# A change to a kernel

A Trainium2 kernel in Tile. Each change is traced through the code before it is run; then its result is given, and at the end why.

## The inputs

From the reference program:

~~~python
D_MODEL = 1024
BATCH = 1
SEQ = 512
DEPTH = 2
HEAD_DIM = 64
N_HEADS = D_MODEL // HEAD_DIM
BRANCH_WIDTH = N_HEADS * HEAD_DIM
N_MIXERS = 2
DILATED_PAIRS = ((128, 1), (512, 4), (2048, 16))
N_DIL_GROUPS = len(DILATED_PAIRS)
T5_BUCKETS = 32
T5_MAX_DISTANCE = 1024
GRID_W = 64
NA_ROWS = 8
NA_COLS = 16
NA_COL_BLOCK = 16
NA_SLAB = NA_COL_BLOCK + NA_COLS
RMS_EPS = 1e-6
NEG_INF = -1e30
N_A_LAYERS = (DEPTH + N_MIXERS - 1) // N_MIXERS
N_B_LAYERS = DEPTH // N_MIXERS
A_IN_COLS = N_DIL_GROUPS * 3 * BRANCH_WIDTH + BRANCH_WIDTH
B_IN_COLS = 4 * BRANCH_WIDTH
kernel_name = "hybrid_dilated_neighbourhood_encoder"
_drawn_inputs = setup_inputs
def setup_inputs(seed: int = 0) -> dict:
    key = jax.random.key(seed)
    ks = jax.random.split(key, 13)
    f32 = jnp.float32
    x = jax.random.normal(ks[0], (BATCH, SEQ, D_MODEL), f32)
    norm_gain = 1.0 + 0.02 * jax.random.normal(ks[1], (DEPTH, D_MODEL), f32)
    a_w_in = jax.random.normal(ks[2], (N_A_LAYERS, D_MODEL, A_IN_COLS), f32) * D_MODEL ** -0.5
    a_w_out = jax.random.normal(ks[3], (N_A_LAYERS, BRANCH_WIDTH, D_MODEL), f32) * BRANCH_WIDTH ** -0.5
    a_q_gain = 1.0 + 0.02 * jax.random.normal(ks[4], (N_A_LAYERS, N_DIL_GROUPS, HEAD_DIM), f32)
    a_k_gain = 1.0 + 0.02 * jax.random.normal(ks[5], (N_A_LAYERS, N_DIL_GROUPS, HEAD_DIM), f32)
    t5_bias = 0.1 * jax.random.normal(ks[6], (N_DIL_GROUPS * N_HEADS, T5_BUCKETS), f32)
    b_w_in = jax.random.normal(ks[7], (N_B_LAYERS, D_MODEL, B_IN_COLS), f32) * D_MODEL ** -0.5
    b_w_out = jax.random.normal(ks[8], (N_B_LAYERS, BRANCH_WIDTH, D_MODEL), f32) * BRANCH_WIDTH ** -0.5
    b_q_gain = 1.0 + 0.02 * jax.random.normal(ks[9], (N_B_LAYERS, HEAD_DIM), f32)
    b_k_gain = 1.0 + 0.02 * jax.random.normal(ks[10], (N_B_LAYERS, HEAD_DIM), f32)
    b_rpb = 0.1 * jax.random.normal(ks[11], (N_B_LAYERS, N_HEADS, 2 * NA_ROWS - 1, 2 * NA_COLS - 1), f32)
    return {"x": x, "norm_gain": norm_gain, "a_w_in": a_w_in, "a_w_out": a_w_out,
            "a_q_gain": a_q_gain, "a_k_gain": a_k_gain, "t5_bias": t5_bias,
            "b_w_in": b_w_in, "b_w_out": b_w_out, "b_q_gain": b_q_gain,
            "b_k_gain": b_k_gain, "b_rpb": b_rpb}
def setup_inputs(seed=0):
    import zlib
    import numpy as np
    out = dict(_drawn_inputs(seed))
    spreads = {}
    factors = {'norm_gain': 8.0,
     'a_q_gain': 8.0,
     'a_k_gain': 8.0,
     't5_bias': 8.0,
     'b_q_gain': 8.0,
     'b_k_gain': 8.0,
     'b_rpb': 7.248}
    for name, (base, spread) in spreads.items():
        noise = np.random.default_rng([zlib.crc32(name.encode()), seed]).standard_normal(out[name].shape)
        drawn = base * np.exp(spread * noise) if base else spread * noise
        out[name] = __import__('jax').numpy.asarray(drawn.astype(out[name].dtype))
    for name, factor in factors.items():
        out[name] = (out[name] * factor).astype(out[name].dtype)
    return out
~~~

## The kernel

This version passes the check below. Parts that the changes do not touch are left out, as marked.

~~~python
import math
from contextlib import ExitStack
from functools import partial
from itertools import chain, cycle, islice
import numpy as np
import concourse.bass as bass
import concourse.tile as tile
from concourse import mybir
from concourse.masks import make_identity
from concourse._compat import with_exitstack
F32 = mybir.dt.float32
F32R = mybir.dt.float32r
# ... lines 13 to 16 left out
PSUM = bass.MemoryType.PSUM
DRAM = bass.MemoryType.DRAM
P = 128
S = 512
D = 1024
DH = 64
NHC = 8
KT = 8
EPS = 1e-6
SCALE = DH ** -0.5
BIG = 1e30
EXT = S + 64
# ... lines 29 to 31 left out
PB = 4
# ... lines 33 to 52 left out
):
# ... lines 54 to 58 left out
    wk = ctx.enter_context(tc.tile_pool(name="wk", bufs=2))
    ps_acc = ctx.enter_context(tc.tile_pool(name="ps_acc", bufs=4, space=PSUM))
    ps_side = ctx.enter_context(tc.tile_pool(name="ps_side", bufs=4, space=PSUM))
    dr = ctx.enter_context(tc.tile_pool(name="dr", bufs=1, space=DRAM))
    def sb(t, off, dims):
        return bass.AP(t.tensor, t.offset + off, [t.ap[0]] + dims)
    mid_rc = lambda t: sb(t, 64, [[128, 3], [1, 8], [8, 16]])
    edge_rc = lambda t: sb(t, 0, [[448, 2], [1, 8], [8, 8]])
    mid_q = lambda t: sb(t, 0, [[128, 3], [16, 8], [1, 16]])
    edge_q = lambda t: sb(t, 384, [[64, 2], [8, 8], [1, 8]])
    mid_o = lambda t: sb(t, 64, [[128, 3], [16, 8], [1, 16]])
    edge_o = lambda t: sb(t, 0, [[448, 2], [8, 8], [1, 8]])
# ... lines 71 to 74 left out
    def bank(name):
        return ps_side.tile([P, 512], F32, tag="side", name=name)
# ... lines 77 to 80 left out
    one = cp.tile([P, 1], F32, name="one")
# ... lines 82 to 87 left out
    y_d = dr.tile([P, NHC, S], F32, name="y_d")
# ... lines 89 to 99 left out
        for _ in range(3):
# ... lines 101 to 108 left out
    turn, pool = [0], [[2, 5]]
# ... lines 110 to 118 left out
    class Raw:
        def __init__(self, off, cols):
            self.off, self.cols, self.first, self.last, self.tile = off, cols, None, None, None
        def used(self, at):
            self.first = at if self.first is None else min(self.first, at)
            self.last = at if self.last is None else max(self.last, at)
    class Plan:
        def __init__(self):
            self.jobs, self.raws, self.sums = [], [], {}
        def raw(self, off, cols=1024):
            self.raws.append(Raw(off, cols))
            return self.raws[-1]
        def use(self, raw, n):
            step = 384 if n == 384 else 512
            for c in range(0, raw.cols, step):
                raw.used(len(self.jobs))
                self.jobs.append((raw, c, step, min(n, step)))
        def plain(self, off, n, ks):
            per = 1024 // n
            for k in range(0, ks, per):
                m = min(per, ks - k)
                self.use(self.raw(off + k * n, m * n), n)
        def sum(self, at, dst, a, b, eng):
            for raw in (dst, a, b):
                raw.used(at)
            self.sums.setdefault(at, []).append(lambda: eng.tensor_add(home(dst), a.tile, b.tile))
        def add(self, at, dst, off):
            dst.used(at)
            src = lambda: w[:, off : off + dst.cols]
            self.sums.setdefault(at, []).append(
                lambda: nc.gpsimd.dma_start(dst.tile, src(), accum_op=ALU.add)
            )
        def mixed(self, hc):
            b, j = hc * A_HC, len(self.jobs)
            b11, b21, b12, b22 = ([self.raw(b + 2048 * n + 1024 * i) for i in range(2)] for n in range(4))
# ... lines 154 to 167 stand in the diff
                due = max(0, raw.first - (0 if raw.off is None else ahead(raw)))
                if len(free) == SLOTS:
                    due = max(due, free.pop(0) + 1)
                assert due <= raw.first, (due, raw.first)
                free.append(raw.last)
                free.sort()
                at.setdefault(due, []).append(raw)
            return at
# ... lines 176 to 179 left out
    for hc in range(1, NHC):
        plan.mixed(hc)
    plan.plain((NHC - 1) * A_HC + 1024 * KT, 128, KT)
    plan.plain((NHC - 1) * A_HC + 1152 * KT, 128, KT)
    mixed_jobs = len(plan.jobs)
    def outs(b):
# ... lines 186 to 188 left out
    outs(A_OUT)
    for hc in range(NHC):
        plan.plain(B_IN + hc * B_HC, 384, KT)
        plan.plain(B_IN + hc * B_HC + 384 * KT, 128, KT)
    outs(B_OUT)
    def lead(raw):
        return 4 if raw.first < start_jobs else 12 if raw.first < mixed_jobs else 6
# ... lines 196 to 200 left out
    def load(raw):
# ... lines 202 to 204 left out
        dst, src = raw.tile[:, : raw.cols], w[:, raw.off : raw.off + raw.cols]
        if not begun:
            nc.sync.dma_start(dst[:, :512], src[:, :512])
            begun.append(load_x(1, 2))
            dst, src = dst[:, 512:], src[:, 512:]
# ... lines 210 to 214 left out
        for at, (raw, c, step, n) in enumerate(plan.jobs):
# ... lines 216 to 228 left out
    clock = [0.0]
    stamp = {("qk", -1): 0, ("w", -1): 0}
    stamp |= {("yb", -i, "y"): 0 for i in (1, 2, 3)}
    def matmul(o, l, r, share=1, **kw):
        cols = max(r.free_size() / 2.4, l.free_size() / 1.2)
        clock[0] += (cols if r.dtype == F32R else r.free_size() * 4 / 2.4 * l.free_size() / P) / share
        nc.tensor.matmul(o, l, r, **kw)
    def transpose(o, i):
        clock[0] += 109
        nc.tensor.transpose(o, i, ident)
# ... lines 239 to 242 left out
    def mm3_heads(os, lh, ll, rh, rl, last):
        for n, (l, r) in enumerate(((lh, rh), (lh, rl), (ll, rh))):
            for hd in range(2):
                hs = slice(64 * hd, 64 * hd + 64)
                matmul(os[hd], l(hs), r(hs), share=2, start=(n == 0), stop=(last and n == 2))
    timers = []
    def later_on(delay, job):
        timers.append((clock[0] + delay, job))
        timers.sort(key=lambda t: t[0])
# ... lines 252 to 258 left out
    def product(acc, stat, open_, evac, guard=None):
        if open_:
            acc += [ps_acc.tile([P, 512], F32, tag="acc", name="acc") for _ in range(2)]
# ... lines 262 to 273 left out
        acc = {i: ps_acc.tile([P, 512], F32, tag="acc", name="acc") for i in range(4)}
# ... lines 275 to 289 left out
    def project_t(acc):
        acc.append(ps_acc.tile([P, 512], F32, tag="acc", name="acc"))
# ... lines 292 to 295 left out
    def squares(v, ss, i, ns, on_act=True):
# ... lines 297 to 301 left out
        nc.vector.tensor_reduce(
            ss[:, i * ns : (i + 1) * ns], sq.rearrange("p (a b) -> p a b", b=64), axis=AX.X, op=ALU.add
        )
    later = []
    def head_norm(raw, ss, ns, held):
        rs = wk.tile([P, 32], F32, tag="rs", name="rs")
        rsqrt(nc.vector, rs[:, : 4 * ns], ss[:, : 4 * ns], 4 * ns, 1.0 / DH)
        def scale():
            for i in range(4):
# ... lines 311 to 313 left out
                if held:
                    tc.keep_in_program_order(m)
        if held:
            later.append(scale)
        else:
            scale()
    def transpose4(raw, c):
        tp = bank("tp")
# ... lines 322 to 335 stand in the diff
        pa = bank("pa")
        for t in range(4):
            matmul(pa[:, P * t : P * t + P], rs_n[:, t : t + 1].to_broadcast([P, P]), ident, start=True, stop=True)
# ... lines 339 to 341 left out
    pq = wk.tile([P, 4096], F32, tag="pt", name="pt", bufs=1)
    x_all = pq.rearrange("p (k t) -> p k t", k=KT)
    def load_x(k0, k1):
        nc.sync.dma_start(x_all[:, k0:k1, :], xt[:, k0:k1, :])
# ... lines 346 to 355 left out
    busy = bank("busy")
    for _ in range(9):
# ... lines 358 to 363 left out
    for i, (a, b) in enumerate(((0, 3), (1, 4), (2, 5), (6, 7))):
# ... lines 365 to 387 left out
    def mix():
        x11, x12, x21, x22 = (x_all[:, k : k + KH, t : t + H] for t in (0, H) for k in (0, KH))
        t = wk.tile([P, 2, KH, H], F32, tag="tr", name="mixed", bufs=1)
        a, b = t[:, 0], t[:, 1]
        def put(n, src, eng):
            nc.scalar.copy(mix_h[:, n], src)
            eng.tensor_sub(mix_l[:, n], src, mix_h[:, n].bitcast(F32))
# ... lines 395 to 410 left out
        oh = wk.tile([32, 896], F32, tag="k12", name="oh", bufs=1)
# ... lines 412 to 432 left out
    st = {}
    rk = wk.tile([P, 4096], F32, tag="rawk", name="rawk", bufs=1)
    def part(n, cols=512):
# ... lines 436 to 444 left out
        return wk.tile([P, 4, 512], F32, tag="rawq", name="rawq", bufs=1)
    def sums():
        return wk.tile([P, 32], F32, tag="ss", name="ss")
    def project_qk(n, ns, key, hc, guard, first=False, **kw):
        box = []
        def evac(i, acc):
            if not box:
                box.append(raw_q() if key == "rawq" else part(0) if key == "rawk" else raw_b(hc, n))
                box.append(sums())
            raw, ss = box
            dst, src = raw[:, i, :], acc[:, :n]
            if first:
                nc.scalar.copy(dst, src)
                return
            nc.scalar.activation(dst, src, AF.Copy, scale=rs_n[:, i : i + 1])
            squares(raw[:, i, : ns * 64], ss, i, ns, key != "raw")
        tile_of = lambda hn: lambda k, i: hn[:, k, P * i : P * (i + 1)]
        yield from project(tile_of(hn_h), tile_of(hn_l), n, evac, guard, **kw)
        raw, ss = box
        if first:
            st["first"] = raw, ss
            stamp["first",] = clock[0]
            return
        normed(raw, ss, ns, key, hc)
    def normed(raw, ss, ns, key, hc):
        head_norm(raw, ss, ns, key == "raw")
        st[key, hc] = raw
        stamp[key, hc] = clock[0]
    def first_out():
        raw, ss = st.pop("first")
# ... lines 475 to 478 left out
        normed(raw, ss, 8, "rawq", 0)
    def gate_a(hc):
        acc = []
# ... lines 482 to 488 stand in the diff
        acc = []
# ... lines 490 to 497 stand in the diff
        if hc == 0:
            yield from project_qk(512, 8, "rawq", hc, None, first=True, need="na")
            yield from project_qk(512, 4, "rawk", hc, ("rs", "a"), after=renorm)
            yield ("mix",)
            return
        kv, a, b, c, box = part(hc), [], [], [], [sums(), sums()]
        hn = lambda k0, t0: lambda k: (t[:, k0 + k, t0 : t0 + H] for t in (hn_h, hn_l))
        mixed = lambda n: lambda k: (t[:, n, k, :] for t in (mix_h, mix_l))
        def keep(i, acc):
            nc.scalar.copy(kv[:, 2 + i, :], acc)
        def put11(i, acc):
            nc.scalar.copy(kv[:, i, :], acc)
# ... lines 510 to 525 left out
            t = kv[:, 2 + i, :]
            nc.vector.tensor_add(t, t, acc)
            squares(t[:, :256], box[0], 2 + i, 4)
# ... lines 529 to 534 stand in the diff
        yield from product(b, mixed(1), True, put_u)
# ... lines 536 to 552 stand in the diff
            tp = transpose4(raw, g * P)
            nc.scalar.activation(k12[:, g, :], tp, AF.Copy, scale=gk[:, g + 1 : g + 2])
# ... lines 555 to 573 stand in the diff
            yield
        stamp["q", hc] = 0
        st["q", hc] = q0h, q0l, q12, k0h, k0l
    def v_a(hc):
        yield "wait", ("vt", hc), 2500
        vt = st.pop(("vt", hc))
        tp = bank("tp")
        for i in range(4):
            transpose(tp[:, i * P : (i + 1) * P], vt[:, i * P : (i + 1) * P])
        st["v0"] = wk.tile([P, 2, 4, P], F32, tag="k12", name="v0", bufs=1)[:, 0]
        nc.scalar.copy(st["v0"], tp.rearrange("p (i c) -> p i c", i=4))
        yield
    def put_k(parts, g):
        for dh, _, src in parts:
            nc.scalar.activation(dh, src, AF.Copy, scale=gk[:, g : g + 1])
        for dh, dl, src in parts:
# ... lines 590 to 600 stand in the diff
        stamp["gate", hc] = clock[0]
    def silu(gt, eg):
        for c in range(0, S, S // 2):
            g, e = gt[:, c : c + S // 2], eg[:, c : c + S // 2]
            i = nc.vector.scalar_tensor_tensor(g, e, 1.0, g, op0=ALU.add, op1=ALU.mult)
            tc.keep_in_program_order(i)
            yield
# ... lines 608 to 650 stand in the diff
        stamp["ya", hc, "y"] = 0
    def bias_a(hc):
        e0 = wk.tile([P, 2, 256], F32, tag="e0", name="e0", bufs=1)
        e12 = wk.tile([P, 4, 224], F32, tag="e12", name="e12", bufs=1)
        for hd in range(2):
            h = 2 * hc + hd
            nc.sync.dma_start(
                e0[:, hd, :],
                bass.AP(l0_d.tensor, l0_d.offset + h * 1600 + 127, [[400, 4], [-4, 32], [1, 256]]),
            )
            for g in range(2):
                nc.sync.dma_start(
                    e12[:, 2 * hd + g, :],
                    bass.AP(l12_d.tensor, l12_d.offset + h * 512 + 256 * g + 31, [[0, 4], [-1, 32], [1, 224]]),
                )
        return e0, e12
    def bias_b(hc):
        e = wk.tile([P, 2, 384], F32, tag="k12" if hc % 2 else "e12", name="eb", bufs=1)
        for hd in range(2):
# ... lines 670 to 674 left out
            for i, st in enumerate((120, 56)):
# ... lines 676 to 680 left out
    class turner:
        def __init__(self, run):
            self.run, self.left = run, 4
            self.t = wk.tile([P, 2048], F32, tag="tr", name="tr", bufs=1)
        def put(self, src, n, off):
            dst = sb(self.t, off, [[32, n // P], [self.run, 4], [1, 32]])
            nc.vector.transpose(dst, src[:, :n].rearrange("p (i b k) -> p i b k", b=4, k=32))
        def send(self, dst, wait, pace, key=None):
            run = self.run
            d = dr.tile([4, P, run], F32, tag="td", name="td", bufs=2)
            place = dst.rearrange("p (a x) -> p a x", a=4)
            def write(b):
                tc.keep_in_program_order(nc.sync.dma_start(d[b], self.t[:, b * run : b * run + run]))
            def read(b):
                src = d[b].rearrange("(a k) x -> k a x", a=4)
                tc.keep_in_program_order(nc.sync.dma_start(place[32 * b : 32 * b + 32], src))
                self.left -= 1
                if key and not self.left:
                    stamp[key] = clock[0]
# ... lines 700 to 724 stand in the diff
                cs, n = (64, 192) if t == 0 else (0, 192) if t == 3 else (0, 256)
                tiles.append((t, [bank("log") for _ in range(2)], cs, n))
            for t, lgs, cs, n in tiles:
                ks = slice(P * t + cs, P * t + cs + n)
                qs = slice(P * t, P * t + P)
                mm3_heads(
                    [lg[:, cs : cs + n] for lg in lgs],
                    lambda hs: q0h[hs, qs], lambda hs: q0l[hs, qs],
                    lambda hs: k0h[hs, ks], lambda hs: k0l[hs, ks], False,
                )
# ... lines 735 to 747 stand in the diff
                            )
            return [
                (hd, t, *minima(hd, t, lgs[hd], cs, n)) for t, lgs, cs, n in tiles for hd in range(2)
            ]
        def minima(hd, t, lg, cs, n):
# ... lines 753 to 761 stand in the diff
                in1=e0[:, hd, cs : cs + n],
                scale=1.0,
                scalar=3.0e38,
                op0=ALU.add,
                op1=ALU.min,
                accum_out=mn[:, 0:1],
            )
            v = lambda t_: t_[:, 256:512].rearrange("p (g c) -> p g c", g=2)
            nc.vector.tensor_tensor_reduce(
                out=v(pr),
# ... lines 772 to 774 left out
                scalar=mn[:, 0:1],
                op0=ALU.add,
                op1=ALU.min,
                accum_out=mn[:, 1:2],
            )
            return pr, pr[:, cs:512], mn
# ... lines 781 to 847 stand in the diff
                    exponents(row, mn)
                    normalise(row, mn)
                yield 4000
                for hd, t, pr, _, _ in held:
                    turn_p(hd, t, pr)
                    yield
# ... lines 854 to 861 stand in the diff
        def pump(until=None):
            while True:
                tick()
                if until is not None and until in stamp:
                    return
                if wait[0] is not None:
                    key, delay = wait[0]
                    if key not in stamp:
                        assert until is None, (key, until)
                        return
                    due[0] = max(due[0], stamp[key] + delay)
                    wait[0] = None
                if until is None and clock[0] < due[0]:
                    return
                v = next(side, "end")
                if v == "end":
                    assert until is None or until in stamp, until
                    return
                if isinstance(v, tuple):
                    wait[0] = v[1:]
                else:
                    due[0] = clock[0] + (next(gap[0]) if v is None else v)
# ... lines 884 to 888 left out
    def out_product(key, sink):
        acc = {}
        def step(k, tiles):
            h, l = next(wsteps)
            for i, f in enumerate(tiles):
                c = slice(P * i, P * i + P)
                mm3(acc[f], h[:, c], l[:, c], st["y_h"][:, k, :], st["y_l"][:, k, :], k == 0, k == KT - 1)
                if k == KT - 1:
                    sink(f, acc[f])
                yield
        for f in range(4):
            acc[f] = ps_acc.tile([P, 512], F32, tag="acc", name="acc")
# ... lines 901 to 912 left out
        acc[7] = ps_acc.tile([P, 512], F32, tag="acc", name="acc")
# ... lines 914 to 939 left out
    def main_b(hc):
        yield from project_qk(384, 4, "raw", hc, ("qk", hc - 1) if hc else ("rs", "b"))
        acc = []
# ... lines 943 to 945 left out
        gt = wk.tile([P, S], F32, name="gt", **third)
# ... lines 947 to 953 left out
    def side_b(hc):
        if hc >= 2 and far(hc - 2):
            yield "wait", ("raw", hc), 1500
# ... lines 957 to 961 left out
        yield "wait", ("raw", hc), 12000 if hc < NHC - 1 else 11000
        raw = st.pop(("raw", hc))
        e = st.pop(("e", hc))
        qh = wk.tile([P, 512], F32R, tag="q0h", name="qh", bufs=1)
        ql = wk.tile([P, 512], F32R, tag="q0l", name="ql", bufs=1)
        kh = wk.tile([P, EXT], F32R, tag="k0h", name="kh", bufs=1)[:, :S]
        kl = wk.tile([P, EXT], F32R, tag="k0l", name="kl", bufs=1)[:, :S]
        tp = transpose4(raw, 0)
        for src, dst in ((mid_rc(tp), mid_q(qh)), (edge_rc(tp), edge_q(qh))):
            nc.scalar.copy(dst, src)
        for src, h, l in (
            (mid_rc(tp), mid_q(qh), mid_q(ql)),
            (edge_rc(tp), edge_q(qh), edge_q(ql)),
        ):
            nc.vector.tensor_sub(l, src, h.bitcast(F32))
        yield 2500 if hc < NHC - 1 else 2000
        tp = transpose4(raw, P)
# ... lines 979 to 981 left out
        pt, turners = pq[:, 2048 * (hc % 2) : 2048 * (hc % 2) + 2048], []
        at = lambda a, hd, i: 448 * a + 224 * hd + 32 * i
        def scores(u):
            lgs = [bank("log") for _ in range(2)]
            for b in (2 * u, 2 * u + 1):
                if b < 3:
                    m = lambda t_, hs: t_[hs, P * b : P * b + 256]
                else:
                    m = lambda t_, hs: sb(t_[hs], 0, [[384, 2], [1, P]])
                qs = slice(P * b, P * b + P)
                o = 256 * (b % 2)
                mm3_heads(
                    [lg[:, o : o + 256] for lg in lgs],
                    lambda hs: qh[hs, qs], lambda hs: ql[hs, qs], lambda hs: m(kh, hs), lambda hs: m(kl, hs), True,
                )
            return [(hd, u, softmax(hd, u, lgs[hd])) for hd in range(2)]
        def softmax(hd, u, lg):
            pr = wk.tile([P, 512], F32, tag="p", name="p", bufs=PB)
            for b in (2 * u, 2 * u + 1):
                mn = wk.tile([P, 4], F32, tag="mn", name="mn", bufs=4)
# ... lines 1002 to 1008 left out
                for rows, c in parts:
                    nc.vector.tensor_tensor_reduce(
# ... lines 1011 to 1015 left out
                        op0=ALU.add,
                        op1=ALU.min,
                        accum_out=mn[rows, 0:1],
                    )
                nc.scalar.activation(
                    pr[:, o : o + n], pr[:, o : o + n], AF.Exp, bias=mn[:, 0:1], scale=-1.0, accum_out=mn[:, 2:3]
                )
                normalise(pr[:, o : o + n], mn)
            return pr
        def turn_p(hd, u, pr):
            tp = bank("tp")
            n = 4 if u == 0 else 3
            for i in range(n):
                transpose(tp[:, i * P : (i + 1) * P], pr[:, i * P : (i + 1) * P])
            dst = sb(pt, at(0, hd, 4 * u), [[32, n], [448, 4], [1, 32]])
            nc.vector.tensor_copy(dst, tp[:, : n * P].rearrange("p (i a r) -> p i a r", i=n, a=4))
        def weigh():
            assert not any(t.left for t in turners)
            o = bank("o")
            mms = []
            for d, n, m, i, a in (
                (64, 128, 0, 0, 0), (0, 64, 0, 6, 0), (192, 256, 2, 3, 0), (448, 64, 3, 6, 2),
                (64, 256, 1, 1, 0), (320, 128, 3, 5, 0),
            ):
                q = [[32, min(n // 32, 4)], [1, 32]]
                p = [[448, min(n // 32, 4)], [1, 32]]
# ... lines 1042 to 1052 stand in the diff
            held += scores(u)
            yield 1200 if u == 0 else 2400
        if far(hc):
            turned = turner(448)
            turners.append(turned)
# ... lines 1058 to 1071 stand in the diff
            yield from main_a(hc)
        yield from out_product("ya", sink_a)
        gap[0] = cycle((500, 500, 800))
        for hc in range(2):
            st["e", hc] = bias_b(hc)
        for hc in range(NHC):
            yield from main_b(hc)
        yield from out_product("yb", sink_b)
    def side():
        for k in range(KT):
            norm(0, k, x_all[:, k, :])
            if k:
                square_a(k - 1)
# ... lines 1085 to 1091 stand in the diff
        scale_x()
        stamp["xn",] = 0
        yield 2000
        yield from mix()
        stamp["mix",] = 0
        yield "wait", ("first",), 500
# ... lines 1098 to 1100 left out
        st["e", 0] = bias_a(0)
        yield from q_a(0)
        for hc in range(NHC):
# ... lines 1104 to 1108 left out
        stamp["ya", KT - 1, "y"] = 0
        yield "wait", ("x", KT - 1), 800
# ... lines 1111 to 1114 left out
        row_scale(row_sums(st.pop("ssq")))
        stamp["rs", "b"] = 0
        yield 5000
        st["rs_half"] = wk.tile([P, 2, S], F32, tag="q12", name="rs_half", bufs=1)[:, 0]
        nc.scalar.mul(st["rs_half"], spread(), 0.5)
        stamp["rs", "all"] = 0
        for hc in range(NHC):
# ... lines 1122 to 1137 left out
    for base, n, mid, dil, step in ((0, 384, 191, 1, 1), (384, 256, 127, 4, 1), (640, 256, 127, 4, 4)):
# ... lines 1139 to 1145 left out
def _layout(x, norm_gain, a_w_in, a_w_out, a_q_gain, a_k_gain, t5_bias,
# ... lines 1147 to 1149 left out
    wa, wao = f(a_w_in)[0].reshape(KT, P, -1), f(a_w_out)[0].reshape(KT, P, D)
    wb, wbo = f(b_w_in)[0].reshape(KT, P, -1), f(b_w_out)[0].reshape(KT, P, D)
    def outs(w):
        k = KT - 1
        blk = (w[:k, :, :512], w[:k, :, 512:896], w[k:, :, :512], w[k:, :, 512:896], w[:, :, 896:])
        return [b.transpose(1, 0, 2).reshape(P, -1) for b in blk]
    def cols(w, starts):
        blk = np.concatenate([w[:, :, s : s + P] for s in starts], axis=2)
        return blk.transpose(1, 0, 2).reshape(P, -1)
    parts = []
    for hc in range(NHC):
        c = lambda g, i: (3 * g + i) * D + P * hc
        parts.append(cols(wa, [c(1, 1), c(2, 1), c(1, 2), c(2, 2)]))
        parts.append(cols(wa, [c(0, 0), c(1, 0), c(2, 0), c(0, 1)]))
        parts.append(cols(wa, [c(0, 2)]))
        parts.append(cols(wa, [9 * D + P * hc]))
    parts += outs(wao)
    for hc in range(NHC):
        parts.append(cols(wb, [i * D + P * hc for i in range(3)]))
        parts.append(cols(wb, [3 * D + P * hc]))
    parts += outs(wbo)
    w = np.concatenate(parts, axis=1)
    hg = np.concatenate([f(a_q_gain)[0], f(a_k_gain)[0], f(b_q_gain), f(b_k_gain)]).T
    hg = np.concatenate([hg, hg])
    rt = f(b_rpb)[0].transpose(0, 2, 1)
# ... lines 1175 to 1181 stand in the diff
def kernel(**inputs):
    import concourse.bacc as _bacc
    from concourse.bass_utils import run_bass_kernel_spmd as _run
    nc = _bacc.Bacc("TRN2", target_bir_lowering=False, num_devices=1)
    arrays, args = {}, []
    for name, a in zip(_NAMES, _layout(**inputs)):
        a = np.ascontiguousarray(a)
        arrays[f"in_{name}"] = a
        args.append(nc.dram_tensor(f"in_{name}", a.shape, mybir.dt.from_np(a.dtype), kind="ExternalInput").ap())
    args.append(nc.dram_tensor("out_0", (D, S), F32, kind="ExternalOutput").ap())
# ... lines 1192 to 1195 left out
    o = o.T.reshape(64, 8, D).transpose(1, 0, 2)[np.argsort(_GRID_ROWS)]
    return np.ascontiguousarray(o).reshape(1, S, D)
~~~

## The check

Each version is built for the chip and then run in the instruction-level simulator with its race detector on. The run must end, and the outputs must be finite and agree with the reference within bounds. A version can fail by a data race, a semaphore race, a deadlock, NaN or inf, wrong values, a read of memory that it has not written, or a refusal by the build. The simulator fills memory that was never written with NaN and refuses most reads of bytes that still belong to an earlier tile. Tile gives a tile its slot at its first write; tiles of one tag take their slots in the order in which the code first writes them, while other ready work may be reordered; a deadlock over slots is found when the kernel is built.

## Change 1, to the kernel above

~~~diff
--- before.py
+++ after.py
@@ -154,14 +154,16 @@
             gate = self.raw(b - A_HC + 1152 * KT)
             v = self.raw(b - A_HC + 1024 * KT)
             t2 = [self.raw(None) for _ in range(2)]
-            for part in (b11, gate, b21, b11, t2, b22, b12, v, t2):
+            late = hc == 1
+            order = (b11, gate, b21, b11, t2, b22, b12, v, t2) if late else (b11, gate, b21, v, b11, t2, b22, b12, t2)
+            for part in order:
                 for raw in part if isinstance(part, list) else [part]:
                     self.use(raw, 128 if raw in (gate, v) else 512)
             for i in range(2):
-                self.add(j + 2 + 2 * i, b11[i], b12[i].off)
-                self.sum(j + 9 + 2 * i, t2[i], b11[i], b22[i], nc.gpsimd)
+                self.add(j + (2 if late else 3) + 2 * i, b11[i], b12[i].off)
+                self.sum(j + (9 if late else 11) + 2 * i, t2[i], b11[i], b22[i], nc.vector)
                 self.add(j + 15 + 2 * i, b12[i], b22[i].off)
-                self.add(j + 17 + 2 * i, t2[i], b21[i].off)
+                self.add(j + (17 if late else 19) + 2 * i, t2[i], b21[i].off)
         def loads(self, ahead):
             at, free = {}, []
             for raw in sorted(self.raws, key=lambda r: r.first):
@@ -322,14 +324,10 @@
         for i in range(4):
             transpose(tp[:, i * P : (i + 1) * P], raw[:, i, c : c + P])
         return tp
-    def to_tjr(t):
-        return t.rearrange("p (j t r) -> p t j r", t=4, j=4)
-    def to_trj(t):
-        return t.rearrange("p (j s) -> p s j", j=4)
-    def trj(t):
-        return t.rearrange("p (s j) -> p s j", j=4)
-    def tjr(t):
+    def by_class(t):
         return t.rearrange("p (t j r) -> p t j r", t=4, j=4)
+    def by_place(t):
+        return t.rearrange("p (t r j) -> p t j r", t=4, j=4)
     ng = cp.tile([P, 2, KT], F32, name="ng")
     rs_n = cp.tile([P, 4], F32, name="rs_n")
     def spread():
@@ -482,7 +480,7 @@
         yield from project_t(acc)
         gt = wk.tile([P, S], F32, tag="gt", name="gt", bufs=2)
         eg = wk.tile([P, S], F32, tag="eg", name="eg", bufs=1)
-        nc.scalar.mul(tjr(gt), to_tjr(acc[0]), 0.5)
+        nc.scalar.mul(gt, acc[0], 0.5)
         nc.scalar.activation(eg, gt, AF.Tanh)
         gated(hc, gt, eg)
     def v0_a(hc):
@@ -490,8 +488,8 @@
         yield from project_t(acc)
         home = "q12" if hc < NHC - 1 else "tr"
         vt = wk.tile([P, 1024], F32, tag=home, name="vt", bufs=1)
-        nc.scalar.copy(trj(vt[:, 64:EXT]), to_trj(acc[0]))
-        nc.gpsimd.tensor_copy(vt[:, 0:64], vt[:, EXT - 64 : EXT])
+        nc.scalar.copy(by_place(vt[:, 64:EXT]), by_class(acc[0]))
+        nc.scalar.copy(vt[:, 0:64], vt[:, EXT - 64 : EXT])
         st["vt", hc] = vt
         stamp["vt", hc] = clock[0]
     def main_a(hc):
@@ -529,6 +527,9 @@
         yield from product(a, hn(0, 0), True, keep, ("w", hc - 2))
         yield from gate_a(hc - 1)
         yield from product(a, hn(KH, 0), False, put11)
+        if hc > 1:
+            yield "scored", hc - 1
+            yield from v0_a(hc - 1)
         yield "q", hc - 1
         box.append(raw_q())
         yield from product(c, mixed(0), True, put_v)
@@ -536,17 +537,19 @@
         yield from product(c, mixed(3), False, put12)
         yield from product(b, mixed(2), False, put22)
         normed(box[2], box[1], 8, "rawq", hc)
-        yield from v0_a(hc - 1)
+        if hc == 1:
+            yield from v0_a(hc - 1)
         yield from product(b, hn(KH, H), False, put21)
         if hc == NHC - 1:
             st["y_h"] = big.tile([P, KT, S], F32R, tag="yh", name="y_h")
             st["y_l"] = big.tile([P, KT, S], F32R, tag="yl", name="y_l")
         normed(kv, box[0], 4, "rawk", hc)
         if hc == NHC - 1:
+            yield ("back",)
             yield from v0_a(hc)
             yield from gate_a(hc)
     def k_a(hc):
-        yield "wait", ("rawk", hc), 10000
+        yield "wait", ("rawk", hc), 14000 if hc == 0 else 12500 if hc == NHC - 1 else 10000
         k12 = wk.tile([P, 2, 512], F32, tag="k12", name="k12", bufs=1)
         raw = st.pop(("rawk", hc))
         for g in range(2):
@@ -555,19 +558,21 @@
             yield
         st["k12", hc] = k12, raw[:, :, 256:]
     def q_a(hc):
-        yield "wait", ("rawq", hc), 9000
+        yield "wait", ("rawq", hc), 9000 if hc else 17000
         raw = st.pop(("rawq", hc))
         q0h = wk.tile([P, 512], F32R, tag="q0h", name="q0h", bufs=1)
         q0l = wk.tile([P, 512], F32R, tag="q0l", name="q0l", bufs=1)
         k0h = wk.tile([P, EXT], F32R, tag="k0h", name="k0h", bufs=1)
         k0l = wk.tile([P, EXT], F32R, tag="k0l", name="k0l", bufs=1)
         q12 = wk.tile([P, 2, 512], F32, tag="q12", name="q12", bufs=1)
-        tp = transpose4(raw, 3 * P)
-        put_k([(trj(k0h[:, 64:EXT]), trj(k0l[:, 64:EXT]), to_trj(tp))], 0)
+        tp = bank("tp")
+        for i in range(4):
+            transpose(tp[:, i * P : i * P + P].rearrange("p (r j) -> p j r", j=4), raw[:, i, 3 * P :])
+        put_k([(k0h[:, 64:EXT], k0l[:, 64:EXT], tp)], 0)
         yield
         tp = transpose4(raw, 0)
-        nc.scalar.copy(tjr(q0h), to_tjr(tp))
-        nc.vector.tensor_sub(tjr(q0l), to_tjr(tp), tjr(q0h.bitcast(F32)))
+        nc.scalar.copy(q0h, tp)
+        nc.vector.tensor_sub(q0l, tp, q0h.bitcast(F32))
         yield
         for g in range(2):
             nc.scalar.copy(q12[:, g, :], transpose4(raw, P + P * g))
@@ -590,11 +595,12 @@
             nc.vector.scalar_tensor_tensor(
                 dl, src, gk[:, g : g + 1], dh.bitcast(F32), op0=ALU.mult, op1=ALU.subtract
             )
-    def side_by_side(o, mms, first=True):
+    def side_by_side(mms, outs=1):
         for i, (d, v, r) in enumerate(mms):
             for hd in range(2):
                 hs = slice(64 * hd, 64 * hd + 64)
-                matmul(d(o[hs]), v(hs), r(hd), start=(first and i == 0), stop=(i == len(mms) - 1))
+                matmul(d(hs), v(hs), r(hd), share=2 * outs if i < 32 and outs > 1 else 2,
+                       start=i < outs, stop=i >= len(mms) - outs)
     def gated(hc, gt, eg):
         st["gate", hc] = gt, silu(gt, eg)
         chores.append(st["gate", hc][1])
@@ -608,43 +614,30 @@
     def normalise(pr, mn):
         nc.vector.reciprocal(mn[:, 3:4], mn[:, 2:3])
         nc.scalar.activation(pr, pr, AF.Copy, scale=mn[:, 3:4])
-    def put_y(hc, o, permuted, last):
+    def put_y(hc, o, last):
         gt, rest = st.pop(("gate", hc))
         for _ in rest:
             pass
-        if last and permuted:
-            for c in range(4):
-                q = slice(P * c, P * c + P)
-                of = lambda t: t.rearrange("p (s x) -> p s x", x=16)[:, :, 4 * c : 4 * c + 4]
-                nc.vector.tensor_mul(of(gt), of(gt), of(o))
-                src = gt.rearrange("p (t ja x) -> p x ja t", t=4, ja=8)[:, 4 * c : 4 * c + 4]
-                h, l = (t[:, hc, q].rearrange("p (x ja t) -> p x ja t", x=4, ja=8) for t in (st["y_h"], st["y_l"]))
-                nc.scalar.copy(h, src)
-                nc.vector.tensor_sub(l, src, h.bitcast(F32))
-            return
-        if permuted and hc < NHC - 2:
-            nc.vector.tensor_mul(gt, gt, o)
-            send = lambda: tc.keep_in_program_order(nc.sync.dma_start(y_d[:, hc, :], gt))
-            later_on(3000, send)
-            stamp["w", hc] = 0
-            return
-        h, l, src = st["y_h"][:, hc, :], st["y_l"][:, hc, :], gt
-        if permuted:
-            nc.vector.tensor_mul(gt, gt, o)
-            src = gt.rearrange("p (t ja x) -> p x ja t", t=4, ja=8)
-            h, l = (t.rearrange("p (x ja t) -> p x ja t", t=4, ja=8) for t in (h, l))
-        else:
-            for grid, line in ((mid_rc, mid_o), (edge_rc, edge_o)):
-                nc.vector.tensor_mul(grid(gt), grid(gt), line(o))
-        nc.scalar.copy(h, src)
-        (nc.vector if last else nc.gpsimd).tensor_sub(l, src, h.bitcast(F32))
-        stamp["ya" if permuted else "yb", hc, "y"] = 0
+        h, l = st["y_h"][:, hc, :], st["y_l"][:, hc, :]
+        for grid, line in ((mid_rc, mid_o), (edge_rc, edge_o)):
+            nc.vector.tensor_mul(grid(gt), grid(gt), line(o))
+        nc.scalar.copy(h, gt)
+        (nc.vector if last else nc.gpsimd).tensor_sub(l, gt, h.bitcast(F32))
+        stamp["yb", hc, "y"] = 0
+    def weighed(hc, os):
+        gt, rest = st.pop(("gate", hc))
+        for _ in rest:
+            pass
+        for j in range(4):
+            g = by_class(gt)[:, :, j]
+            nc.vector.tensor_mul(g, g, os[j][:, :P].rearrange("p (t r) -> p t r", t=4))
+        return gt
     def y_back(hcs, tag):
         t = wk.tile([P, 4, S], F32, tag=tag, name="yr", bufs=1)
         nc.sync.dma_start(t[:, : len(hcs), :], y_d[:, hcs[0] : hcs[-1] + 1, :])
         return t
-    def y_split(t, j, hc):
-        src = t[:, j, :].rearrange("p (t ja x) -> p x ja t", t=4, ja=8)
+    def y_split(t, hc):
+        src = t.rearrange("p (t ja x) -> p x ja t", t=4, ja=8)
         h, l = (u[:, hc, :].rearrange("p (x ja t) -> p x ja t", x=16, ja=8) for u in (st["y_h"], st["y_l"]))
         nc.scalar.copy(h, src)
         (nc.vector if hc % 2 else nc.gpsimd).tensor_sub(l, src, h.bitcast(F32))
@@ -700,25 +693,28 @@
             for b in range(4):
                 later_on(pace * b, partial(write, b))
                 later_on(wait + pace * b, partial(read, b))
-        def move(self, dst, pace, key):
-            run = self.run
-            place = dst.rearrange("p (a x) -> p a x", a=4)
-            def step(n):
-                for b in range(4):
-                    a = (b + n) % 4
-                    src = self.t[32 * a : 32 * a + 32, b * run : b * run + run]
-                    tc.keep_in_program_order(nc.sync.dma_start(place[32 * b : 32 * b + 32, a, :], src))
-                self.left -= 1
-                if not self.left:
-                    stamp[key] = clock[0]
-            for n in range(4):
-                later_on(pace * n, partial(step, n))
     def attn_a(hc):
         e0, e12 = st.pop(("e", hc))
         q0h, q0l, q12, k0h, k0l = st.pop(("q", hc))
         k12, v12 = st.pop(("k12", hc))
-        pts, turners = [pq], []
-        at = lambda t, a, hd, i: 2048 * (t // 2) + 512 * a + 256 * hd + 128 * (t % 2) + 32 * i
+        last = hc == NHC - 1
+        t0 = pq if last else wk.tile([P, 2048], F32, tag="tr", name="pt0", bufs=1)
+        run = 1024 if last else 512
+        moved = []
+        at = lambda t, hd: 32 * (4 * hd + t)
+        def turn(hd, t, pr, n):
+            dst = sb(pq, at(t, hd) + 256 * (4 - n), [[256, n], [1024, 4], [1, 32]])
+            src = pr[:, 512 - P * n : 512]
+            nc.vector.transpose(dst, src.rearrange("p (i b k) -> p i b k", b=4, k=32))
+        def move(n):
+            place = t0.rearrange("p (a x) -> p a x", a=4)
+            for b in range(4):
+                a = (b + n) % 4
+                src = pq[32 * a : 32 * a + 32, 1024 * b : 1024 * b + 512]
+                tc.keep_in_program_order(nc.sync.dma_start(place[32 * b : 32 * b + 32, a, :], src))
+            moved.append(n)
+            if len(moved) == 4:
+                stamp["pt", hc] = clock[0]
         def scores(u):
             tiles = []
             for t in (2 * u, 2 * u + 1):
@@ -735,13 +731,13 @@
             for t, lgs, cs, n in tiles:
                 for g in range(2):
                     for j in range(4):
-                        c = P * j + 32 * t
+                        c = P * t + 32 * j
                         for hd in range(2):
                             hs = slice(64 * hd, 64 * hd + 64)
                             matmul(
                                 lgs[hd][32 * j : 32 * j + 32, 256 + P * g : 384 + P * g],
                                 q12[hs, g, c : c + 32],
-                                k12[hs, g, P * j : P * j + P],
+                                by_class(k12[hs, g, :])[:, :, j],
                                 share=2,
                                 start=False,
                                 stop=(g == 1),
@@ -753,9 +749,9 @@
             pr = wk.tile([P, 512], F32, tag="p", name="p", bufs=PB)
             mn = wk.tile([P, 4], F32, tag="mn", name="mn", bufs=4)
             if t == 0:
-                nc.gpsimd.memset(pr[:, 0:64], 0.0)
+                nc.vector.memset(pr[:, 0:64], 0.0)
             if t == 3:
-                nc.gpsimd.memset(pr[:, 192:256], BIG)
+                nc.vector.memset(pr[:, 192:256], BIG)
             nc.vector.tensor_tensor_reduce(
                 out=pr[:, cs : cs + n],
                 in0=lg[:, cs : cs + n],
@@ -781,67 +777,37 @@
         def exponents(row, mn):
             nc.scalar.activation(row, row, AF.Exp, bias=mn[:, 1:2], scale=-1.0, accum_out=mn[:, 2:3])
         def turn_p(hd, t, pr):
-            tp = bank("tp")
-            for i in range(4):
+            turn(hd, t, pr, 2)
+            tp = bank("tp")[:, :256]
+            for i in range(2):
                 transpose(tp[:, i * P : (i + 1) * P], pr[:, i * P : (i + 1) * P])
-            dst = sb(pts[0], at(t, 0, hd, 0), [[32, 4], [512, 4], [1, 32]])
-            nc.vector.tensor_copy(dst, tp.rearrange("p (i a r) -> p i a r", i=4, a=4))
+            dst = sb(pq, at(t, hd), [[256, 2], [1024, 4], [1, 32]])
+            nc.vector.tensor_copy(dst, tp.rearrange("p (i a r) -> p i a r", i=2, a=4))
         def weigh():
-            assert not any(t.left for t in turners)
-            o, v0 = bank("o"), st.pop("v0")
+            os, v0 = [bank("o") for _ in range(4)], st.pop("v0")
             mms = []
             for g in range(2):
-                for j in range(4):
-                    c = P * g
+                for b in range(4):
+                    for j in range(4):
+                        own = slice(32 * j, 32 * j + 32)
+                        c, d = P * g, 1024 * b + 256 * (2 + g)
+                        mms.append((
+                            lambda hs, j=j: os[j][hs, :P],
+                            lambda hs, own=own, b=b, c=c: v12[own, b, c + hs.start : c + hs.stop],
+                            lambda hd, own=own, d=d: pq[own, d + at(0, hd) : d + at(0, hd) + P],
+                        ))
+            for i in range(4):
+                (ta, ia), (tb, ib) = ((i - 1, 1), (i, 0)) if i else ((0, 0), (3, 1))
+                n, m = 32 * (tb - ta), 256 * (ib - ia) + 32 * (tb - ta)
+                for a in range(4):
                     mms.append((
-                        lambda t_, j=j: sb(t_, 32 * j, [[256, 2], [P, 2], [1, 32]]),
-                        lambda hs, j=j, c=c: v12[:, j, c + hs.start : c + hs.stop],
-                        lambda hd, g=g, j=j: sb(pts[0], at(0, j, hd, 2 + g), [[2048, 2], [128, 2], [1, 32]]),
+                        lambda hs, a=a, d=32 * ta, n=n: sb(os[a][hs], d, [[n, 2], [1, 32]]),
+                        lambda hs, i=i: v0[:, i, hs],
+                        lambda hd, d=run * a + 256 * ia + 32 * ta, m=m: sb(t0, d + 128 * hd, [[m, 2], [1, 32]]),
                     ))
-            for i in range(4):
-                (t0, i0), (t1, i1) = ((i - 1, 1), (i, 0)) if i else ((0, 0), (3, 1))
-                mms.append((
-                    lambda t_, d=P * t0, n=P * (t1 - t0): sb(t_, d, [[n, 2], [32, 4], [1, 32]]),
-                    lambda hs, i=i: v0[:, i, hs],
-                    lambda hd, t0=t0, i0=i0, n=at(t1, 0, 0, i1) - at(t0, 0, 0, i0): sb(
-                        pts[0], at(t0, 0, hd, i0), [[n, 2], [512, 4], [1, 32]]
-                    ),
-                ))
-            side_by_side(o, mms)
-            return o
-        if hc < NHC - 1:
-            for u in range(2):
-                turned = turner(512)
-                turners.append(turned)
-                def finish(turned, hd, t, pr, row, mn):
-                    normalise(row, mn)
-                    turned.put(pr, 512, 256 * hd + 128 * (t % 2))
-                for n, (hd, t, pr, row, mn) in enumerate(scores(u)):
-                    later_on(1300 * n, partial(exponents, row, mn))
-                    later_on(1300 * n + 1300, partial(finish, turned, hd, t, pr, row, mn))
-                key = ("pt", hc, u)
-                later_on(10000, partial(turned.move, pq[:, 2048 * u : 2048 * u + 2048], 1500, key))
-                yield 9500
-            if hc + 1 < NHC:
-                st["e", hc + 1] = bias_a(hc + 1)
-            yield from v_a(hc)
-            yield from q_a(hc + 1)
-            yield "wait", ("pt", hc, 1), 6000
-            if hc < NHC - 2:
-                put_y(hc, weigh(), True, False)
-                yield
-                return
-            back = y_back(range(4), "tr")
-            yield "wait", ("rawk", hc + 1), 0
-            put_y(hc, weigh(), True, False)
-            for n in range(4):
-                y_split(back, n, n)
-            yield "wait", ("q", hc + 1), 0
-            back = y_back(range(4, NHC - 2), "rawq")
-            yield 4000
-            for n in range(4, NHC - 2):
-                y_split(back, n - 4, n)
-        else:
+            side_by_side(mms, 4)
+            return os
+        if last:
             for u in range(2):
                 held = scores(u)
                 for _, _, _, row, mn in held:
@@ -854,8 +820,53 @@
             yield from v_a(hc)
             yield "wait", ("gate", hc), 500
             stamp["ya", "turned"] = 0
-            put_y(hc, weigh(), True, True)
+            gt = weighed(hc, weigh())
+            for c in range(4):
+                src = gt.rearrange("p (t ja x) -> p x ja t", t=4, ja=8)[:, 4 * c : 4 * c + 4]
+                h, l = (
+                    t[:, hc, P * c : P * c + P].rearrange("p (x ja t) -> p x ja t", x=4, ja=8)
+                    for t in (st["y_h"], st["y_l"])
+                )
+                nc.scalar.copy(h, src)
+                nc.vector.tensor_sub(l, src, h.bitcast(F32))
             yield
+            return
+        def finish(hd, t, pr, row, mn):
+            normalise(row, mn)
+            turn(hd, t, pr, 4)
+        for u in range(2):
+            for n, (hd, t, pr, row, mn) in enumerate(scores(u)):
+                later_on(1300 * n, partial(exponents, row, mn))
+                later_on(1300 * n + 1300, partial(finish, hd, t, pr, row, mn))
+            if u:
+                stamp["scored", hc] = 0
+                for n in range(4):
+                    later_on(8500 + 1000 * n, partial(move, n))
+            yield 9500
+        st["e", hc + 1] = bias_a(hc + 1)
+        yield from v_a(hc)
+        yield from q_a(hc + 1)
+        yield 2000
+        yield "wait", ("pt", hc), 6000
+        yield "wait", ("gate", hc), 4000
+        gt = weighed(hc, weigh())
+        if hc < NHC - 2:
+            send = lambda: tc.keep_in_program_order(nc.sync.dma_start(y_d[:, hc, :], gt))
+            later_on(3000, send)
+            stamp["w", hc] = 0
+            yield
+            return
+        back = y_back(range(4), "tr")
+        stamp["back",] = 0
+        yield "wait", ("rawk", hc + 1), 0
+        y_split(gt, hc)
+        for n in range(4):
+            y_split(back[:, n, :], n)
+        yield "wait", ("q", hc + 1), 0
+        back = y_back(range(4, NHC - 2), "rawq")
+        yield 4000
+        for n in range(4, NHC - 2):
+            y_split(back[:, n - 4, :], n)
     pending = []
     def run(main, side):
         due, wait = [0.0], [None]
@@ -1042,11 +1053,11 @@
                 if n == 256:
                     q, p = [[P, 2]] + q, [[32, 2]] + p
                 mms.append((
-                    lambda t_, d=d, q=q: sb(t_, d, q),
+                    lambda hs, d=d, q=q: sb(o[hs], d, q),
                     lambda hs, m=m: raw[:, m, 256 + hs.start : 256 + hs.stop],
                     lambda hd, p=p, i=i, a=a: sb(pt, at(a, hd, i), p),
                 ))
-            side_by_side(o, mms)
+            side_by_side(mms)
             return o
         held = []
         for u in range(2):
@@ -1058,14 +1069,14 @@
             for hd, u, pr in held:
                 turned.put(pr, 512 if u == 0 else 384, 224 * hd + 128 * u)
             later_on(9000, partial(turned.send, pt[:, :1792], 9500, 1200))
-            pending.append(lambda: put_y(hc, weigh(), False, False))
+            pending.append(lambda: put_y(hc, weigh(), False))
             return
         for args in held:
             turn_p(*args)
             yield 1000
         if hc == NHC - 1:
             stamp["yb", "turned"] = 0
-        put_y(hc, weigh(), False, hc == NHC - 1)
+        put_y(hc, weigh(), hc == NHC - 1)
         yield
     def main():
         for hc in range(NHC):
@@ -1085,7 +1096,7 @@
             stamp["na", k] = 0
             yield 1000
         square_a(KT - 1)
-        yield 3000
+        yield 8000
         row_scale(row_sums(st.pop("ssq")))
         yield 3000
         stamp["rs", "a"] = 0
@@ -1175,7 +1186,7 @@
     rpb = np.stack([rt[:, :, 7 - r + _GRID_ROWS] for r in _GRID_ROWS], axis=1).reshape(P, 248)
     oh, mask = _constants()
     norm_gain = norm_gain.reshape(2, KT, P).transpose(2, 0, 1)
-    xt = x[0].reshape(P, 4, KT, P).transpose(3, 2, 1, 0).reshape(P, KT, S)
+    xt = x[0].reshape(4, 32, 4, KT, P).transpose(4, 3, 0, 2, 1).reshape(P, KT, S)
     xg = x[0].reshape(8, 64, KT, P)[_GRID_ROWS].transpose(3, 2, 1, 0).reshape(P, KT, S)
     return [xt, xg, w, norm_gain, hg, t5_bias.T, rpb, oh, mask]
 _NAMES = ["xt", "xg", "w", "norm_gain", "head_gain", "t5t", "rpb", "onehot", "maskc"]
~~~

### Trace

1. The hunks, in order.
- `mixed`: for hc > 1 the `v` weight job moves up to follow `b21`; `add`/`sum` job indices shift; the `t2` sum moves from `nc.gpsimd` to `nc.vector`.
- `to_tjr`, `to_trj`, `trj`, `tjr` are replaced by `by_class` and `by_place`.
- `gate_a`: flat `mul` from `acc[0]` into `gt`.
- `v0_a`: PSUM to `vt` (tag `q12` or `tr`) through the new views; the wrap copy moves to ScalarE.
- `main_a`: `v0_a(hc - 1)` moves up for hc > 1, behind `"scored"`; a new `("back",)` guard.
- `k_a`, `q_a`: delays change; `q_a` transposes fp32 into a strided view of a `side` bank; the k0 and q0 copies become flat.
- `side_by_side`: takes `outs`; new `start`/`stop` rule.
- `put_y` loses `permuted`; `weighed` is new; `y_split` takes a slice.
- `turner.move` is removed; `attn_a` gains `t0` (tag `tr`), `turn`, `move` and a new `pq` layout.
- `scores`: query columns `P * t + 32 * j`, strided `k12` operand.
- `minima`: memsets move to VectorE.
- `turn_p`, `weigh`: four `o` banks, matmuls on 32-partition operands.
- Tail of `attn_a` rewritten; layer B calls adapted; one delay; new `xt` token order.

2. Plan indices. Each 1024-column raw at step 512 gives two jobs; `gate` and `v` (n = 128) also step 512, so two jobs each. Old order: b11 j..j+3, gate j+4..5, b21 j+6..9, b11 j+10..13, t2 j+14..17, b22 j+18..21, b12 j+22..25, v j+26..27, t2 j+28..31. New order: v j+10..11, b11 j+12..15, t2 j+16..19, b22 j+20..23, b12 j+24..27, t2 j+28..31. The add into `b11[i]` at j+3, j+5 follows its first uses (j..j+1, j+2..j+3) and precedes j+12. The sum at j+11, j+13 precedes t2's use at j+16. The add into `b12` at j+15, j+17 precedes j+24. The add into `t2[i]` at j+19, j+21 follows its uses j+16..17, j+18..19 and precedes j+28. `main_a` consumes a, gate, a, v, c, b, c, b, b, which matches the order. `SLOTS` is left out.

3. Token order. `xt` holds token 128t + 4r + j at column 128t + 32j + r. `by_place(vt)` writes column 128t + 4r + j from `by_class(acc[0])`, so `vt` is in natural order, as the old `trj` was. `q0h` and `gt` are flat in (t j r), the old `tjr` order. `by_class(k12[hs, g, :])[:, :, j]` gives class j in order (t, r), the old column block `P * j`. Query columns `P * t + 32 * j` pick class j, block t. These agree.

4. The `q_a` transpose. The output view `"p (r j) -> p j r"` sends input row 32j + r to column 4r + j, natural order, with an innermost step of 4 fp32 elements. The Trainium skill (PSUM — Partial Sum Buffer) ties misplaced stepped outputs to 1- and 2-byte transposes, and says a strided output sets bits only on the columns it addresses. The data is fp32, all 128 columns of each block are written, and nothing accumulates.

5. `pq` layout. Column = 1024a + 256i + 128hd + 32t + r; the largest is 3072 + 768 + 128 + 96 + 31 = 4095. `turn` with n = 4 transposes 32×32 blocks: source block (i, b), partition quadrant a (query class) lands in quadrant a at run b. For i = 2, 3 the keys are class-local, so `pq[own, 1024b + 256(2+g) + 128hd ...]` holds key block b against queries (t, r) of class j, and `v12[own, b]` holds rows (j, r) of tile b. The contraction matches. `move(n)` copies columns 1024b..1024b+511 of quadrant a into `t0` quadrant b, run a; n = 0..3 covers all 16 pairs. With `run` = 512, `t0` offset 512a + 256i + 128hd + 32t fits. For `last`, `turn(…, 2)` writes i = 2, 3 and the copy writes i = 0, 1 with a at stride 1024, matching `run` = 1024.

6. Group-0 matmuls: i = 0 has (0,0),(3,1): n = 96, m = 352, so offset 352 = 256 + 96. i = 1 has (0,1),(1,0): m = −224, start 256, second block at 32, which is i = 0, t = 1. The negative step is a correct address.

7. `start` flags. `mms` has 32 + 16 = 48 entries. Entries 0..3 (g = 0, b = 0, j = 0..3) open `os[0..3]`, each for hd 0 (partitions 0–63) and hd 1 (64–127), disjoint quadrants, all 128 columns. Entries 44..47 stop `os[0..3]`. In layer B, `outs` = 1 reproduces the old flags.

8. Row tiles into one bank: can two collide? Entries 0..31 use K = 32 operands starting at partition 32j, so row tile j. Bank `os[j]` takes only row tile j among these, in two column halves, so they stay apart. Entries 32..47 use `v0[:, i, hs]` with K = 128. Entry 32 writes `os[0]`, last written by entry 28 (row tile 0); entry 33 writes `os[1]`, last written by entry 29 (rows 32–63); entry 35 writes `os[3]` after entry 31. The same skill page names the hazard for different row tiles of one tiling mode; here the mode changes and the full-height matmul covers the small tile's rows. The Trainium skill (TensorE: Matmul & The Clock Gate) states that matmuls start and end in program order and allows tile rows 0/32/64/96, taken from the operands' start, which is 32j for both `v12[own]` and `pq[own]`. The mode change remains the least covered access.

9. Slots. `weigh` needs all four `side` slots. Earlier `side` tiles (`log`, `tp`) have their readers written before `weigh`, so they free; `weighed` reads all four `os` at once after. Tag `tr`: `pt0` is first written by `move`; its readers are in `weigh`. At hc = 6, `weigh` precedes `y_back(range(4), "tr")`, then `stamp["back",]` lets `v0_a(7)` write `vt` in `tr`, which needs `y_split(back…)`. Those splits follow `"wait", ("rawk", 7)` and write `y_h`, as before; `vt`'s ScalarE copy may be traced earlier, and Tile reorders ready work around it.

10. Tag `q12`. `vt(hc-1)` follows `q12(hc-1)`, whose readers are in `scores`; `"scored"` is stamped after both `scores` calls. `v_a` reads `vt`, then `q_a(hc)` takes the slot. The order closes.

11. Trace order of timers. `finish` for u = 1 ends by +5200, before `move` at +8500..11500. `weigh` waits for `("pt", hc)`. The next head's `turn` comes after `weigh`. `send` is queued 3000 after `weighed`, with `("w", hc)` stamped as before. How `run` handles main's yields is left out.

12. Weighing. Layouts, flags and slot orders agree on the printed lines. The riskiest new access is the full-height matmul into `os[a]` just after 32-row tiles; one bank per class, `os[j][hs, :P]`, keeps distinct row tiles apart. The strided transpose output is the next risk, as a refusal. The forecast is a pass.

Verdict before the run: it passes the check (chance of passing: 66 in 100).

### Result

The version passed the check.

## Why change 1 passed

A near version failed with a data race:

~~~text
PsumBankConflict: PSUM bank conflict (core 0): PE WRITE(o_1416) and the earlier PE WRITE(o_1416) both use PSUM bank 7, partitions 0-31, and nothing orders them: the earlier instruction is PE instruction #579 and engine PE is only synchronized with PE instructions through #545. PSUM collision: two Tensor Engine matmuls from different row tiles (stationary operands at SBUF partitions 0 and 32, tiling mode 32x64) write the same PSUM bank quadrant (partitions 0-63 and 0-63) without ordering. The PE array runs different row tiles of one tiling mode concurrently; on trn2 this is NRT error 1004 (PSUM_COLLISION) at 4 or more fp32 columns per matmul and silently wrong sums at 1-2 columns.
[cut]
~~~

From that version to this one (the hunks that bear on the fault; 7 others are left out):

~~~diff
--- before.py
+++ after.py
@@ -596,9 +596,10 @@
                 dl, src, gk[:, g : g + 1], dh.bitcast(F32), op0=ALU.mult, op1=ALU.subtract
             )
-    def side_by_side(o, mms, first=True):
+    def side_by_side(mms, outs=1):
         for i, (d, v, r) in enumerate(mms):
             for hd in range(2):
                 hs = slice(64 * hd, 64 * hd + 64)
-                matmul(d(o[hs]), v(hs), r(hd), start=(first and i == 0), stop=(i == len(mms) - 1))
+                matmul(d(hs), v(hs), r(hd), share=2 * outs if i < 32 and outs > 1 else 2,
+                       start=i < outs, stop=i >= len(mms) - outs)
     def gated(hc, gt, eg):
         st["gate", hc] = gt, silu(gt, eg)
@@ -792,5 +785,5 @@
             nc.vector.tensor_copy(dst, tp.rearrange("p (i a r) -> p i a r", i=2, a=4))
         def weigh():
-            o, v0 = bank("o"), st.pop("v0")
+            os, v0 = [bank("o") for _ in range(4)], st.pop("v0")
             mms = []
             for g in range(2):
@@ -800,5 +793,5 @@
                         c, d = P * g, 1024 * b + 256 * (2 + g)
                         mms.append((
-                            lambda t_, j=j: sb(t_, 32 * j, [[P, 4], [1, 32]]),
+                            lambda hs, j=j: os[j][hs, :P],
                             lambda hs, own=own, b=b, c=c: v12[own, b, c + hs.start : c + hs.stop],
                             lambda hd, own=own, d=d: pq[own, d + at(0, hd) : d + at(0, hd) + P],
@@ -806,13 +799,13 @@
             for i in range(4):
                 (ta, ia), (tb, ib) = ((i - 1, 1), (i, 0)) if i else ((0, 0), (3, 1))
-                mms.append((
-                    lambda t_, d=P * ta, n=P * (tb - ta): sb(t_, d, [[n, 2], [32, 4], [1, 32]]),
-                    lambda hs, i=i: v0[:, i, hs],
-                    lambda hd, ta=ta, ia=ia, n=256 * (ib - ia) + 32 * (tb - ta): sb(
-                        t0, at(ta, hd) + 256 * ia, [[n, 2], [run, 4], [1, 32]]
-                    ),
-                ))
-            side_by_side(o, mms)
-            return o
+                n, m = 32 * (tb - ta), 256 * (ib - ia) + 32 * (tb - ta)
+                for a in range(4):
+                    mms.append((
+                        lambda hs, a=a, d=32 * ta, n=n: sb(os[a][hs], d, [[n, 2], [1, 32]]),
+                        lambda hs, i=i: v0[:, i, hs],
+                        lambda hd, d=run * a + 256 * ia + 32 * ta, m=m: sb(t0, d + 128 * hd, [[m, 2], [1, 32]]),
+                    ))
+            side_by_side(mms, 4)
+            return os
         if last:
             for u in range(2):
~~~

The riskiest place is the first 32 entries of `mms` in `weigh`. Their operands `v12[own, b, ...]` and `pq[own, ...]` with `own = slice(32 * j, 32 * j + 32)` are 32-partition row tiles, and `j` is the innermost loop, so different row tiles run back to back.

The near version had `o, v0 = bank("o"), st.pop("v0")` and wrote `sb(t_, 32 * j, [[P, 4], [1, 32]])`: all four row tiles into one bank at disjoint columns. The message names two PE writes to `o_1416`, stationary operands at partitions 0 and 32, mode 32x64, partitions 0-63: likely `j` = 0 and `j` = 1 for `hd` = 0.

The rule stands in the message and in the Trainium skill (PSUM — Partial Sum Buffer), which agree: row tiles of one tiling mode may not write one bank quadrant unordered. Queue order is not enough.

Here `os, v0 = [bank("o") for _ in range(4)], ...` and `os[j][hs, :P]` give each row tile its own bank, and `start=i < outs` opens each bank once per half. The earlier kernel used one bank safely because `v12[:, j, ...]` spanned all 128 partitions. The step from 32-row tiles to `v0[:, i, hs]` in one bank was not run on a chip.

The trace in hindsight. Step 8 decided it: one bank per row tile, `os[j][hs, :P]`, exactly what the near version lacked. The result settles, for the build and simulator only, the points on the strided fp32 transpose output (step 4), the negative step m = −224 (step 6), the mode change (step 8) and the `tr` slot order (step 9). Step 8 closed the mode change partly on program order, which the message shows does not protect row tiles of one mode. Steps 2 and 11 rested on left-out lines (`SLOTS`, `run`); step 9 assumed Tile would reorder around `vt`'s copy.

To carry over. When a change cuts matmul operands to 32-partition slices starting at different partitions, list for each PSUM tile which row tiles write it. Different row tiles of one tiling mode may not write one bank quadrant without a wait or an explicit drain between them (here each row tile got its own bank); disjoint columns and PE queue order do not suffice.
